# A change to a kernel

A Trainium2 kernel in raw Bass. Each change is traced through the code before it is run; then its result is given, and at the end why.

## The inputs

From the reference program:

~~~python
D_MODEL = 1024
BATCH = 1
SEQ = 128
DEPTH = 2
DEC_BATCH = 1
DEC_SEQ = 128
PAST_LEN = 128
GRID_W = 64
N_EVEN = (DEPTH + 1) // 2
N_ODD = DEPTH // 2
HEAD_DIM = 64
NAT_HEADS = 8
NAT_WIN_H = 8
NAT_WIN_W = 16
DIFF_HEADS = 4
NAT_WIDTH = NAT_HEADS * HEAD_DIM
DIFF_WIDTH = DIFF_HEADS * 2 * HEAD_DIM
EVEN_IN = 3 * NAT_WIDTH + 3 * DIFF_WIDTH
EVEN_OUT = NAT_WIDTH + DIFF_WIDTH
ROPE_THETA = 10000.0
Q_BLOCK = 128
DN_HEADS = 8
DN_DK = 128
DN_DV = 128
DN_QK_WIDTH = DN_HEADS * DN_DK
DN_WIDTH = DN_HEADS * DN_DV
DN_CONV_CH = 2 * DN_QK_WIDTH + DN_WIDTH
DN_CONV = 3
DN_CHUNK = 64
ODD_IN = DN_CONV_CH + 4 * DN_HEADS + DN_WIDTH
N_EXPERTS = 16
N_GROUPS = 4
EXPERTS_PER_GROUP = N_EXPERTS // N_GROUPS
TOP_K = 2
EXPERT_FF = 512
ALPHA = (2 * DEPTH) ** 0.25
BETA = (8 * DEPTH) ** -0.25
EPS = 1e-5
kernel_name = 'nat_diffattn_deltanet_moe_diffusion_step'
F32 = jnp.float32
~~~

The reference program's inputs, by name, type and shape:

~~~text
x_prompt: float32 [1, 128, 1024]
x_sample: float32 [1, 128, 1024]
cache_nat_k: float32 [1, 1, 128, 8, 64]
cache_nat_v: float32 [1, 1, 128, 8, 64]
cache_diff_k: float32 [1, 1, 128, 4, 2, 64]
cache_diff_v: float32 [1, 1, 128, 4, 128]
state_delta: float32 [1, 1, 2, 8, 128, 128]
c: float32 [1, 1024]
c_ctx: float32 [1024]
w_in_even: float32 [1, 1024, 3072]
w_out_even: float32 [1, 1024, 1024]
nat_bias: float32 [1, 8, 15, 31]
diff_lam: float32 [1, 4, 64]
diff_subln: float32 [1, 128]
w_in_odd: float32 [1, 1024, 4128]
conv_odd: float32 [1, 3, 3072]
a_log_odd: float32 [1, 2, 8]
dt_bias_odd: float32 [1, 2, 8]
onorm_odd: float32 [1, 128]
w_out_odd: float32 [1, 1024, 1024]
ada_w: float32 [2, 1024, 6144]
ada_b: float32 [2, 6144]
ln_g: float32 [2, 2, 1024]
ln_b: float32 [2, 2, 1024]
router_w: float32 [1024, 16]
router_b: float32 [16]
moe_wg: float32 [2, 16, 1024, 512]
moe_wu: float32 [2, 16, 1024, 512]
moe_wd: float32 [2, 16, 512, 1024]
~~~

## The kernel

This version passes the check below. Parts that the changes do not touch are left out, as marked.

~~~python
from contextlib import ExitStack
import math
import concourse.bass as bass
from concourse import mybir
P = 128
D = 1024
KC = D // P
T = 256
SLOT = 4096
RING = 6
DEPTH = 2
N_EXP = 16
# ... lines 13 to 20 stand in the diff
LEVELS = 7
# ... lines 22 to 28 left out
for _n, _w in (("ident", 128), ("mean", 128), ("le", 128), ("gt", 128), ("ge", 128), ("lt", 128),
# ... lines 30 to 32 left out
N_CONST = _at
# ... lines 34 to 36 left out
for _n, _w in (("cond", KC * 2), ("ada_b", 192), ("ln_g", 4 * 16), ("ln_b", 4 * 16), ("router", KC * 16),
               ("router_b", 16), ("subln", 1), ("onorm", 1), ("conv", 24 * 3), ("a_log", 16),
               ("dt_bias", 16), ("w_ab", KC * 32)):
# ... lines 40 to 42 left out
def build_program(nc, slots, x_t, consts, even_consts, params, nat_kc, nat_vc, diff_kc, diff_vc, nat_bias, lam_in, state0,
                  y_out, nk_out, nv_out, dk_out, dv_out, st_out):
    ctx = ExitStack()
    with ctx:
        def sb(name, shape):
            return ctx.enter_context(nc.sbuf_tensor(name, shape, F32))
        ring = sb("ring", [P, RING, SLOT])
        res = sb("res", [P, KC, T])
        act_t = sb("act_t", [P, KC, T])
        cst = sb("cst", [P, N_CONST])
        par = sb("par", [P, N_PARAM])
        mod = sb("mod", [P, 192])
# ... lines 55 to 61 stand in the diff
            return cst[:, a:b]
# ... lines 63 to 68 left out
        ident = c_("ident")
        sems = {}
        def S(name):
            if name not in sems:
                sems[name] = ctx.enter_context(nc.semaphore(name))
            return sems[name]
        slot_full = [S(f"slot_full{k}") for k in range(RING)]
        slot_free = [S(f"slot_free{k}") for k in range(RING)]
        mod_v = mod[:, :].rearrange("p (l j c s) -> p l j c s", l=DEPTH, j=6, c=KC)
# ... lines 78 to 85 left out
        cond_t = take(16)
# ... lines 87 to 107 left out
        o_ss = take(16)
# ... lines 109 to 114 stand in the diff
                a_at[0] = 0
            a_at[0] += n
            assert a_at[0] <= 17408, a_at[0]
# ... lines 118 to 162 left out
        for w, f in zip(sets, free_q):
# ... lines 164 to 166 left out
        s0 = act_t[:, :, :].rearrange("p c n -> p (c n)").rearrange("p (d h n) -> p d h n", d=2, h=HEADS)
        def bcast(ap, n):
            return ap.unsqueeze(2).to_broadcast([ap.shape[0], ap.shape[1], n])
# ... lines 170 to 188 stand in the diff
            eng.drain().then_inc(S("phase_done"), 1)
            eng.wait_ge(S("phase_done"), 4 * meet_n[name])
        def at_ring(n0, off=0):
            return (n0 + off) % RING, (n0 + off) // RING
        def wait_slot(eng, n0, off=0, turns=None):
            k, t = at_ring(n0, off)
            if turns is None:
                eng.wait_ge(slot_full[k], 16 * (t + 1))
# ... lines 197 to 221 stand in the diff
            sl = slice(site * 16, site * 16 + 16)
            shift, scale = (mod_v[:, l, j + i].rearrange("p c s -> p (c s)") for i in range(2))
            ch.link(dve.tensor_scalar(scale, scale, 1.0, None, ALU.add))
            ch.link(dve.tensor_tensor(mod_g[:, sl], p_("ln_g")[:, sl], scale, ALU.mult))
            ch.link(dve.tensor_tensor(mod_b[:, sl], p_("ln_b")[:, sl], scale, ALU.mult))
            ch.link(dve.tensor_tensor(mod_b[:, sl], mod_b[:, sl], shift, ALU.add))
        def ln_pe(pe, site):
            for half, (name, src) in enumerate((("ln_mean", res), ("ln_var", act_t))):
                if half == 1:
                    pe.wait_ge(S("ln_sq"), site + 1)
                for c in range(KC):
                    last = pe.matmul(bank[6 + half][:, 0:T], c_("mean"), src[:, c, :], start=(c == 0), stop=(c == KC - 1))
                last.then_inc(S(name), 1)
        def ln_act(act, ch, site):
            act.wait_ge(S("ln_centred"), site + 1)
            act.activation(act_t[:, :, :], res[:, :, :], ACT.Square).then_inc(S("ln_sq"), 1)
# ... lines 238 to 240 left out
            act.activation(t, t, ACT.Exp, scale=-0.5).then_inc(S("ln_rstd"), 1)
        def ln_dve(dve, ch, site):
            dve.wait_ge(S("ln_mean"), site + 1)
            mean = bank[6][:, 0:T].unsqueeze(1).to_broadcast([P, KC, T])
            dve.tensor_tensor(res[:, :, :], res[:, :, :], mean, ALU.subtract).then_inc(S("ln_centred"), 1)
# ... lines 246 to 274 left out
        def second_round(eng, i, n, layer, body, skipped=None):
# ... lines 276 to 281 left out
        def first_slot(eng, i, n, most=2 * T):
# ... lines 283 to 287 left out
        def moe_pe(pe, layer, n0):
# ... lines 289 to 322 left out
            def gate_up_products(n, par, window, wait):
                for m in range(2):
                    k = (n0 + 3 * n + m) % RING
                    if wait:
                        wait_slot(pe, n0, 3 * n + m, wait[0])
# ... lines 328 to 341 left out
            def gate_up(i, n):
                at = first_slot(pe, i, n)
                gate_up_products(n, n % 2, bass.ds(at, P), (i,)).then_inc(S("gu_done"), 1)
                second_round(pe, i, n, L, lambda base: round2(i, n, base))
                pe.wait_ge(S("round2"), nth(i, n) * N_R2 + (N_R2 + 16 * N_R2 * L))
            def round2(i, n, base):
                at = first_slot(pe, i, n, 2 * T - CAP)
                if not (i is None and n == 0):
                    pe.wait_ge(S("he_ready"), nth(i, n) + 16 * L)
                gate_up_products(n, 1 - n % 2, bass.ds(at + CAP, P), None).then_inc(S("round2"), 1)
                wait_slot(pe, n0, 3 * n + 2, i)
# ... lines 353 to 357 left out
            def down(i, n):
                wait_slot(pe, n0, 3 * n + 2, i)
# ... lines 360 to 387 left out
        def moe_act(act, ch, layer, n0):
            L = layer
            act.wait_ge(S("logits"), L + 1)
            act.activation(scores, bank[0][:, 0:32], ACT.Exp, scale=-1.0).then_inc(S("sig_exp"), 1)
            for n in range(4):
                s, q = n // 2, n % 2
                act.wait_ge(S("htok_done"), 4 * L + n + 1)
                act.activation(h_tok[:, s, q * 512:(q + 1) * 512], bank[2 + n][:, :], ACT.Copy).then_inc(S("htok_copied"), 1)
            for c in range(KC):
                act.wait_ge(S("xg_done"), c + 1 + 8 * L)
                act.activation(xg[:, c, 0:512], bank[2 + c % 4][:, :], ACT.Copy).then_inc(S("xg_copied"), 1)
# ... lines 399 to 403 left out
            act.sem_inc(S("y_copied"), 4)
            def silu(i, n):
                act.wait_ge(S("gu_done"), nth(i, n) + (1 + 16 * L))
                act.activation(sg[:, n % 2, :], bank[n % 2][:, :], ACT.Silu).then_inc(S("silu_done"), 1)
                def body(base):
                    act.wait_ge(S("round2"), base + 1)
                    act.activation(sg2, bank[1 - n % 2][:, :], ACT.Silu).then_inc(S("round2"), 1)
                    at = first_slot(act, i, n, 2 * T - CAP)
# ... lines 412 to 417 left out
                for m in range(2):
                    act.sem_inc(slot_free[at_ring(n0, 3 * n + m)[0]], 1)
            def y_copy(i, n):
                at = first_slot(act, i, n)
# ... lines 422 to 427 left out
                act.sem_inc(slot_free[at_ring(n0, 3 * n + 2)[0]], 1)
# ... lines 429 to 441 left out
        def moe_dve(dve, ch, layer, n0):
# ... lines 443 to 524 left out
            def he_product(i, n):
# ... lines 526 to 530 left out
                second_round(dve, i, n, L, body, lambda: dve.sem_inc(S("round2"), N_R2))
# ... lines 532 to 548 left out
        def out_pe(pe, layer, n0):
            for q in range(2):
                k = wait_slot(pe, n0, q)
# ... lines 552 to 559 left out
        def out_dve(dve, ch, layer, n0):
            for q in range(2):
                for b in range(2):
                    dve.wait_ge(S("mix_done"), 4 * layer + 2 * q + b + 1)
                    for o in range(2):
                        for s in range(2):
                            c = 4 * q + 2 * b + o
                            r = res[:, c, s * P:(s + 1) * P]
                            last = dve.scalar_tensor_tensor(r, bank[2 * q + b][:, o * T + s * P:o * T + (s + 1) * P],
                                                            gate_col(layer, 2, c, s), r, ALU.mult, ALU.add)
                dve.sem_inc(slot_free[at_ring(n0, q)[0]], 1)
            ch.link(last)
        BATCHES = [(s, d, hq) for s in range(2) for hq in range(2) for d in range(2)]
        def lev(b2, lv, u):
            return b2 * 2 * (LEVELS - 1) + 2 * (lv - 1) + u + 1
        def delta_pe(pe):
            def tr(i):
# ... lines 577 to 579 left out
                for s in range(2):
# ... lines 581 to 587 stand in the diff
                for c in range(KC):
                    last = pe.matmul(bank[i % 3][:, 0:T], w[:, c, (i % 4) * P:(i % 4 + 1) * P], act_t[:, c, :],
                                     start=(c == 0), stop=(c == KC - 1))
# ... lines 591 to 612 stand in the diff
                last = pe.matmul(bank[7][:, i * 16:i * 16 + 16], c_(m), gv[:, :, d, :], start=True, stop=True)
# ... lines 614 to 616 left out
            for n in range(8):
# ... lines 618 to 620 left out
                for j in range(4):
                    h = 4 * hq + j
                    last = pe.transpose(bank[n % 4][:, j * P:(j + 1) * P],
                                        dqkv[:, s, w * 1024 + h * P:w * 1024 + (h + 1) * P], ident)
# ... lines 625 to 627 left out
            for b2 in range(4):
# ... lines 629 to 643 left out
                for u in range(2):
                    b = 2 * b2 + u
                    w = sets[u]
                    pe.wait_ge(S("xt0_ready"), b + 1)
                    for j in range(4):
# ... lines 649 to 659 stand in the diff
                        if lv == 1:
                            pe.wait_ge(S("x0_copied"), 2 * b2 + u + 1)
                        else:
                            pe.wait_ge(S("x_summed"), lev(b2, lv - 1, u))
# ... lines 664 to 667 left out
                    for u in range(2):
                        w = sets[u]
                        pe.wait_ge(S("ly_copied"), lev(b2, lv, u))
                        if lv == 1:
                            pe.wait_ge(S("at_ready"), 2 * b2 + u + 1)
# ... lines 673 to 675 left out
                        if lv < LEVELS - 1:
# ... lines 677 to 680 left out
                for u in range(2):
# ... lines 682 to 684 left out
                    if s == 1:
                        pe.wait_ge(S("s0_in"), 16)
                        pe.wait_ge(S("x_summed"), lev(b2, LEVELS - 2, u))
# ... lines 688 to 721 left out
            for s in range(2):
                pe.wait_ge(S("do_ready"), s + 1)
                for q in range(2):
                    for j in range(4):
                        c = 4 * q + j
                        last = pe.transpose(bank[2 * s + q][:, j * P:(j + 1) * P],
                                            o_d[:, s, c * P:(c + 1) * P], ident)
# ... lines 729 to 731 left out
            out_pe(pe, 1, OOUT0)
        def delta_act(act, ch):
            ab = ab_raw.rearrange("p (s n) -> p s n", s=2)
            for i in range(24):
# ... lines 736 to 739 left out
                    act.wait_ge(S("conv_sum"), i - 2)
# ... lines 741 to 747 stand in the diff
            act.wait_ge(S("conv_sum"), 24)
            act.activation(conv_o[:, 23 % 3], conv_o[:, 23 % 3], ACT.Silu).then_inc(S("conv_done"), 1)
            for q in range(2):
                for s in range(2):
# ... lines 752 to 758 stand in the diff
            act.activation(beta.rearrange("p (s n) -> p s n", s=2), ab[:, :, 16:32], ACT.Exp, scale=-1.0)\
# ... lines 760 to 763 left out
            act.activation(qk_ss, qk_ss, ACT.Exp, scale=-0.5).then_inc(S("qk_rs"), 1)
# ... lines 765 to 767 left out
            for i, (dst, d) in enumerate(((ev, 0), (ev, 1), (kv, 0), (kv, 1))):
# ... lines 769 to 771 left out
            for n in range(8):
                w, s, hq = n // 4, (n // 2) % 2, n % 2
                act.wait_ge(S("qkt_done"), n + 1)
                act.activation(qk_t[:, w, s, 4 * hq:4 * hq + 4, :], bank[n % 4][:, :].rearrange("p (h n) -> p h n", h=4),
                               ACT.Copy).then_inc(S("qkt_copied"), 1)
            for b2 in range(4):
                for u in range(2):
                    b = 2 * b2 + u
# ... lines 780 to 783 left out
                for u in range(2):
                    b = 2 * b2 + u
                    w = sets[u]
                    act.wait_ge(S("x0_done"), b + 1)
# ... lines 788 to 796 stand in the diff
                        act.activation(w["Y"], bank[3 * u][:, :].rearrange("p (h n) -> p h n", h=4), ACT.Copy)\
                           .then_inc(S("ly_copied"), 1)
                for u in range(2):
                    b = 2 * b2 + u
                    s, d, hq = BATCHES[b]
                    if s == 0:
# ... lines 803 to 805 left out
                        act.activation(st_stage[:, u], bank[3 * u + 1][:, :].rearrange("p (h n) -> p h n", h=4), ACT.Copy)\
# ... lines 807 to 809 left out
            act.activation(o_ss, o_ss, ACT.Exp, scale=-0.5).then_inc(S("o_rs"), 1)
            for s in range(2):
                for q in range(2):
                    act.wait_ge(S("dot_done"), 2 * s + q + 1)
                    act.activation(act_t[:, 4 * q:4 * q + 4, s * P:(s + 1) * P],
                                   bank[2 * s + q][:, :].rearrange("p (h n) -> p h n", h=4), ACT.Copy,
                                   scale=p_("onorm")).then_inc(S("dot_copied"), 1)
            act.wait_ge(S("dot_copied"), 4)
            act.sem_inc(S("dot_banks_free"), 1)
        def delta_pool(pool, ch):
# ... lines 820 to 833 left out
            for b2 in range(4):
# ... lines 835 to 850 left out
                for lv in range(LEVELS):
                    for u in range(2):
# ... lines 853 to 855 left out
                        if lv == 0:
                            pool.wait_ge(S("lt_ready"), b + 1)
                            ch.link(pool.tensor_tensor(w["XT"], w["LT"], mask4(lvl[:, d, 0]), ALU.mult))
                            pool.tensor_tensor(w["XT"], w["XT"], mask4(ident), ALU.add).then_inc(S("xt0_ready"), 1)
                        else:
                            if lv >= 2:
                                pool.wait_ge(S("ly_done"), lev(b2, lv - 1, u))
                            pool.tensor_tensor(w["LM"], w["LT"], mask4(lvl[:, d, lv]), ALU.mult).then_inc(S("lm_ready"), 1)
# ... lines 864 to 870 left out
                if b2 < 2:
                    for u in range(2):
                        st_out_dma(2 * b2 + u)
            pool.wait_ge(S("state_out0"), 32)
            pool.wait_ge(S("state_out1"), 32)
        def delta_dve(dve, ch):
# ... lines 877 to 882 left out
            for i in range(24):
# ... lines 884 to 888 left out
                ch.link(dve.scalar_tensor_tensor(y, z[:, :, 1:129], cw[:, i, 1:2], y, ALU.mult, ALU.add))
# ... lines 890 to 897 stand in the diff
            ch.link(dve.tensor_tensor(xv, ab[:, :, 0:16], p_("dt_bias").unsqueeze(1).to_broadcast([P, 2, 16]), ALU.add))
# ... lines 899 to 906 left out
                              negA.unsqueeze(1).to_broadcast([P, 2, 16]), ALU.mult).then_inc(S("g_ready"), 1)
# ... lines 908 to 913 stand in the diff
                ch.link(dve.tensor_tensor(dsq, qk, qk, ALU.mult))
# ... lines 915 to 928 left out
            for b2 in range(4):
                for u in range(2):
                    b = 2 * b2 + u
# ... lines 932 to 936 left out
                    dve.tensor_tensor(w["AT"], w["DT"], ps(3 * u + 2), ALU.mult).then_inc(S("at_ready"), 1)
# ... lines 938 to 945 stand in the diff
                        if lv < LEVELS - 1:
                            ch.link(dve.tensor_tensor(w["X"], w["X"], ps(3 * u + 2), ALU.add))
                        dve.tensor_tensor(w["XT"], w["XT"], ps(3 * u + 1), ALU.add).then_inc(S("x_summed"), 1)
                        dve.wait_ge(S("x_summed"), lev(b2, lv, u))
                for u in range(2):
                    b = 2 * b2 + u
                    s, d, hq = BATCHES[b]
                    w = sets[u]
                    if s == 1:
# ... lines 955 to 958 left out
                        oo = o_d[:, s, 512 * hq:512 * hq + 512].rearrange("p (h n) -> p h n", h=4)
# ... lines 960 to 964 left out
                    dve.sem_inc(S("xt_final"), 1)
                for u in range(2):
                    b = 2 * b2 + u
# ... lines 968 to 971 left out
                for u in range(2):
                    b = 2 * b2 + u
# ... lines 974 to 976 left out
                    oo = o_d[:, s, 512 * hq:512 * hq + 512].rearrange("p (h n) -> p h n", h=4)
# ... lines 978 to 980 left out
                        ch.link(dve.tensor_tensor(oo, oo, ps(3 * u), ALU.add))
# ... lines 982 to 988 stand in the diff
            ch.link(dve.tensor_reduce(o_ss, dsq.rearrange("p (h n) -> p h n", h=16), AX, ALU.add))
            dve.tensor_scalar(o_ss, o_ss, 1.0 / P, EPS, ALU.mult, ALU.add).then_inc(S("o_ss"), 1)
            dve.wait_ge(S("o_rs"), 1)
            for s in range(2):
                oo = o_d[:, s, :].rearrange("p (h n) -> p h n", h=8)
                ch.link(dve.tensor_tensor(oo, oo, bcast(o_ss[:, s * 8:s * 8 + 8], P), ALU.mult))
                dve.tensor_tensor(o_d[:, s, :], o_d[:, s, :], dgate[:, s, :], ALU.mult).then_inc(S("do_ready"), 1)
            out_dve(dve, ch, 1, OOUT0)
        PAIRS = [(kind, s, c) for kind in range(2) for s in range(2) for c in range(4)]
        @block.tensor
# ... lines 999 to 1012 stand in the diff
                for c in range(KC):
# ... lines 1014 to 1019 stand in the diff
                col = (0, 512, 1536, 2048)[wi]
                if n >= 2:
                    pe.wait_ge(S("ht_copied"), n - 1)
                for j in range(4):
                    last = pe.transpose(bank[4 + n % 2][:, j * P:(j + 1) * P], qkv[:, s, col + j * P:col + (j + 1) * P], ident)
                last.then_inc(S("ht_done"), 1)
            pe.wait_ge(S("ht_copied"), 8)
            pe.wait_ge(S("even_in"), 112)
            def sc(p):
                kind, s, c = PAIRS[p]
                if p >= 2:
                    pe.wait_ge(S("exp_done"), 2 * (p - 1))
                for j in range(2):
                    bk = bank[p % 2 + 6 * j]
# ... lines 1034 to 1036 left out
                    last = pe.matmul(bk[:, 0:P], q, heads_t[r, 2 * kind + 1, s, c, :], start=True, stop=not biased_)
                    if biased_:
                        last = pe.matmul(bk[:, 0:P], ident, bias[:, 2 * c + j, :], start=False, stop=True)
                    if s == 1:
                        cache = nkc if kind == 0 else dkc
                        last = pe.matmul(bk[:, P:2 * P], q, cache[r, c, :], start=True, stop=True)
# ... lines 1043 to 1073 left out
                last.then_inc(S("pv_done"), 1)
# ... lines 1075 to 1088 stand in the diff
                if kind == 1:
                    pe.wait_ge(S("o_normed"), 1)
                for j in range(4):
                    last = pe.transpose(bank[g][:, j * P:(j + 1) * P], o_tok[:, s, kind * 512 + j * P:kind * 512 + (j + 1) * P], ident)
                last.then_inc(S("ot_done"), 1)
            pe.wait_ge(S("ot_copied"), 4)
            out_pe(pe, 0, EOUT0)
# ... lines 1096 to 1098 left out
            moe_pe(pe, 0, MOE0)
# ... lines 1100 to 1106 left out
            moe_pe(pe, 1, MOE1)
# ... lines 1108 to 1110 left out
            for s in range(2):
                for q in range(2):
                    for j in range(4):
                        last = pe.transpose(bank[2 * s + q][:, j * P:(j + 1) * P], res[:, 4 * q + j, s * P:(s + 1) * P], ident)
                    last.then_inc(S("yt_done"), 1)
        @block.scalar
        def _(act):
# ... lines 1118 to 1125 stand in the diff
                q, s = n // 2, n % 2
                if q in (3, 4) and s == 1:
                    continue
                act.wait_ge(S("proj_done"), n + 1)
                dst = qkv[:, s, q * 512:(q + 1) * 512]
                act.activation(dst, bank[n % 4][:, :], ACT.Copy, scale=(0.125 if q in (0, 3) else 1.0))\
                   .then_inc(S("proj_act"), 1)
                act.wait_ge(S("proj_act"), 1 + len([m for m in range(n) if not (m // 2 in (3, 4) and m % 2 == 1)]))
# ... lines 1134 to 1140 stand in the diff
                wi, s = n // 2, n % 2
                act.wait_ge(S("ht_done"), n + 1)
                act.activation(heads_t[:, wi, s], bank[4 + n % 2][:, :].rearrange("p (c n) -> p c n", c=4), ACT.Copy)\
                   .then_inc(S("ht_copied"), 1)
            def ptc(p):
# ... lines 1146 to 1150 left out
                act.activation(probs_t[:, p % 2].rearrange("p j n -> p (j n)")[:, 0:n], bank[2 + p % 2][:, 0:n], ACT.Copy)\
                   .then_inc(S("pt_copied"), 1)
            def oc(g):
                kind, s = g // 2, g % 2
                act.wait_ge(S("pv_done"), 4 * g + 4)
                act.activation(o_tok[:, s, kind * 512:(kind + 1) * 512], bank[4][:, :], ACT.Copy)\
                   .then_inc(S("o_copied"), 1)
            for p in range(18):
                if p < 16:
# ... lines 1160 to 1163 left out
                    for j in range(2):
                        act.wait_ge(S("max_done"), 2 * p + j + 1)
# ... lines 1166 to 1173 stand in the diff
                    oc((p - 2) // 4)
            act.wait_ge(S("o_ms"), 1)
            ch.link(act.activation(rms[:, 0:8], rms[:, 0:8], ACT.Ln))
            act.activation(rms[:, 0:8], rms[:, 0:8], ACT.Exp, scale=-0.5).then_inc(S("o_rms"), 1)
            for g in range(2):
                act.wait_ge(S("ot_done"), g + 1)
                act.activation(act_t[:, 0:4, g * P:(g + 1) * P], bank[g][:, :].rearrange("p (c n) -> p c n", c=4), ACT.Copy)\
                   .then_inc(S("ot_copied"), 1)
            for g in range(2):
                act.wait_ge(S("ot_done"), g + 3)
                act.activation(act_t[:, 4:8, g * P:(g + 1) * P], bank[2 + g][:, :].rearrange("p (c n) -> p c n", c=4),
                               ACT.Copy, scale=sub_g).then_inc(S("ot_copied"), 1)
# ... lines 1186 to 1188 left out
            moe_act(act, ch, 0, MOE0)
# ... lines 1190 to 1196 left out
            moe_act(act, ch, 1, MOE1)
# ... lines 1198 to 1200 left out
            for g in range(4):
                s, q = g // 2, g % 2
                act.wait_ge(S("yt_done"), g + 1)
                act.activation(y_tok[:, s, q * 512:(q + 1) * 512], bank[g][:, :], ACT.Copy).then_inc(S("y_ready"), 1)
        @block.vector
# ... lines 1206 to 1214 stand in the diff
# ... lines 1215 to 1218 left out
# ... lines 1219 to 1230 stand in the diff
                t1 = rope_1.rearrange("p (h n) -> p h n", h=8)
# ... lines 1232 to 1241 left out
                if q == 3:
# ... lines 1243 to 1249 stand in the diff
            def mxp(p):
# ... lines 1251 to 1255 left out
                                      AX, ALU.max, negate=True).then_inc(S("max_done"), 1)
# ... lines 1257 to 1264 stand in the diff
                kind, s, c = PAIRS[q]
# ... lines 1266 to 1285 left out
            for s in range(2):
# ... lines 1287 to 1293 stand in the diff
            meet(dve, "dve")
            ln_dve(dve, ch, 0)
            meet(dve, "dve")
            moe_dve(dve, ch, 0, MOE0)
# ... lines 1298 to 1304 left out
            moe_dve(dve, ch, 1, MOE1)
            meet(dve, "dve")
            ln_dve(dve, ch, 3)
            meet(dve, "dve")
# ... lines 1309 to 1317 stand in the diff
                    sp.dma_start(ring[:, k, :], slots[bass.ds(turn * RING + (RING + k), 1)].rearrange("a p n -> (a p) n")).then_inc(slot_full[k], 16)
        @block.gpsimd
        def _(pool):
            ch = Chain(pool, "pool_step")
# ... lines 1322 to 1336 stand in the diff
            meet(pool, "pool")
# ... lines 1338 to 1351 left out
def shape_constants():
    import numpy as np
# ... lines 1354 to 1357 left out
    lv = []
# ... lines 1359 to 1374 left out
    out["rank4"] = np.broadcast_to(4.0 - np.arange(4), (P, 4))
    out["rank16"] = np.broadcast_to(16.0 - np.arange(16), (P, 16))
    return [np.ascontiguousarray(np.concatenate([np.asarray(out[n], f) for n in names], 1)) for names in (CONST_W, EVEN_W)]
def kernel(**inputs):
    import numpy as np
    import concourse.bacc as bacc
    from concourse.bass_utils import run_bass_kernel_spmd as run
    a = {k: np.asarray(v) for k, v in inputs.items()}
    def rows(w, n):
        k, m = w.shape
        return w.reshape(k // P, P, m // n, n).transpose(2, 1, 0, 3).reshape(m // n, P, (k // P) * n)
    def feat(v):
        v = v.reshape(v.shape[:-1] + (-1, P))
        return np.moveaxis(v, -1, 0)
    def moe_slots(l):
        g = np.stack([np.stack([rows(a["moe_wg"][l, e], FF)[0], rows(a["moe_wu"][l, e], FF)[0],
                                rows(a["moe_wd"][l, e], D)[0]]) for e in range(N_EXP)])
# ... lines 1392 to 1400 stand in the diff
        return np.broadcast_to(v.reshape(1, -1), (P, v.size))
    par = {
        "cond": feat(np.stack([a["c_ctx"], a["c"][0]])).transpose(0, 2, 1).reshape(P, -1),
        "ada_b": np.repeat(feat(a["ada_b"]).reshape(P, 96), 2, axis=1),
        "ln_g": np.repeat(feat(a["ln_g"]).reshape(P, 32), 2, axis=1),
        "ln_b": np.repeat(feat(a["ln_b"]).reshape(P, 32), 2, axis=1),
        "router": rows(a["router_w"], 16)[0],
# ... lines 1408 to 1413 left out
        "w_ab": rows(np.ascontiguousarray(w_odd[:, 3072:3104]), 32)[0],
    }
    params = np.ascontiguousarray(np.concatenate([par[n] for n in PARAM_W], 1))
# ... lines 1417 to 1420 left out
    consts, even_consts = shape_constants()
# ... lines 1422 to 1440 left out
~~~

## The check

Each version is built for the chip and then run in the instruction-level simulator with its race detector on. The run must end, and the outputs must be finite and agree with the reference within bounds. A version can fail by a data race, a semaphore race, a deadlock, NaN or inf, wrong values, a read of memory that it has not written, or a refusal by the build. The simulator fills memory that was never written with NaN and refuses most reads of bytes that still belong to an earlier tile.

## Change 1, to the kernel above

~~~diff
--- before.py
+++ after.py
@@ -13,8 +13,11 @@
 FF = 512
 FC = FF // P
 HEADS = 8
-ADA_A, EIN0, ADA_B, EOUT0, MOE0, OIN0, ADA_C, OOUT0, MOE1, N_SLOTS = 0, 4, 10, 22, 24, 72, 80, 88, 90, 138
-SLOTS_FIRST, SLOTS_EVEN, SLOTS_ODD = 4, 12, 8
+EIN0, EOUT0, MOE0, OIN0, OOUT0, MOE1, N_SLOTS = 4, 22, 24, 72, 88, 90, 138
+ADA_SLOTS = (list(range(4)) + [EIN0 + 2 * q + 1 for q in range(6)] + [EIN0 + 12 + q for q in range(6)]
+             + [OIN0 + 2 * q + 1 for q in range(8)])
+POOL_JOBS = (0, 2, 10, 11, 12, 13, 14)
+ADA_FIRST, ADA_PROJ, ADA_EVEN, N_ADA = 4, 10, 16, 24
 CAP = 128
 ALPHA = (2 * DEPTH) ** 0.25
 EPS = 1e-5
@@ -55,7 +58,8 @@
         small = sb("small", [P, 680])
         arena = sb("arena", [P, 17408])
         flags = ctx.enter_context(nc.sbuf_tensor("flags", [P, 2, N_EXP], mybir.dt.int32))
-        ada_row = sb("ada_row", [2, 512])
+        ones = sb("ones", [P, 1])
+        ada_prod = sb("ada_prod", [P, 512])
         bank = [ctx.enter_context(nc.psum_tensor(f"bank{i}", [P, 512], F32)) for i in range(8)]
         def c_(name):
             a, b = CONST_W[name]
@@ -109,6 +113,7 @@
         ab_raw = take(64)
         rstd = arena[:, 0:T]
         o_d = sb("o_delta", [P, 2, 1024])
+        ada_acc = o_d[:, :, :].rearrange("p b (s n) -> p b s n", s=2)
         a_at = [0]
         def ar(n, reset=False):
             if reset:
@@ -170,19 +175,14 @@
         block = ctx.enter_context(nc.Block())
         class Chain:
             def __init__(self, eng, name):
-                self.eng, self.sem, self.n, self.off = eng, S(name), 0, None
+                self.eng, self.sem, self.n = eng, S(name), 0
             def link(self, ins):
                 ins.then_inc(self.sem, 1)
                 self.n += 1
-                self.eng.wait_ge(self.sem, self.n if self.off is None else self.off + self.n)
-            def enter(self, i, per):
-                self.off = i * per
-                self.mark = self.n
-                self.per = per
-            def leave(self, times):
-                assert self.n - self.mark == self.per, self.n - self.mark
-                self.off = None
-                self.n = self.mark + times * self.per
+                self.eng.wait_ge(self.sem, self.n)
+            def post(self, ins):
+                ins.then_inc(self.sem, 1)
+                self.n += 1
         meet_n = {}
         def meet(eng, name):
             meet_n[name] = meet_n.get(name, 0) + 1
@@ -197,25 +197,53 @@
             else:
                 eng.wait_ge(slot_full[k], turns * 16 + 16 * (t + 1))
             return k
-        def ada_rows(pe, n0, q, job, bk):
-            k = wait_slot(pe, n0, q)
+        def ada_wait(eng, job):
+            eng.wait_ge(S("ada_by_dve"), job + 1)
+            if job in POOL_JOBS:
+                eng.wait_ge(S("ada_by_pool"), POOL_JOBS.index(job) + 1)
+        def ada_part(eng, ch, streams, job, chunks=range(KC)):
+            k, t = at_ring(ADA_SLOTS[job])
             w = ring[:, k, :].rearrange("p (c n) -> p c n", c=KC)
+            if chunks[0] == 0:
+                eng.wait_ge(slot_full[k], 16 * (t + 1))
+                if job >= 2:
+                    eng.wait_ge(S("ada_sums"), job - 1)
+            for c in chunks:
+                for s in streams:
+                    acc, col = ada_acc[:, job % 2, s, :], cond_t[:, 2 * c + s:2 * c + s + 1]
+                    if c == 0:
+                        ins = eng.tensor_scalar(acc, w[:, c, :], col, None, ALU.mult)
+                    elif eng is nc.gpsimd:
+                        ch.link(eng.tensor_scalar(ada_prod[:, :], w[:, c, :], col, None, ALU.mult))
+                        ins = eng.tensor_tensor(acc, acc, ada_prod[:, :], ALU.add)
+                    else:
+                        ins = eng.scalar_tensor_tensor(acc, w[:, c, :], col, acc, ALU.mult, ALU.add)
+                    if c == KC - 1 and s == streams[-1]:
+                        ins.then_inc(S("ada_by_pool" if eng is nc.gpsimd else "ada_by_dve"), 1)
+                    elif c < KC - 1 and s == streams[0] and len(streams) == 2:
+                        ch.post(ins)
+                    else:
+                        ch.link(ins)
+            if 1 in streams and chunks[-1] == KC - 1:
+                ada_wait(eng, job)
+                eng.sem_inc(slot_free[k], 1)
+        def ada_dve(dve, ch, job, chunks=range(KC)):
+            ada_part(dve, ch, (0,) if job in POOL_JOBS else (0, 1), job, chunks)
+        def ada_pool(pool, ch, first, end):
+            for job in range(first, end):
+                if job in POOL_JOBS:
+                    ada_part(pool, ch, (1,), job)
+        def ada_sum(pe, job, bk):
+            ada_wait(pe, job)
             if job >= 1:
                 pe.wait_ge(S("ada_stored"), job)
-            for c in range(KC):
-                last = pe.matmul(bk[0:2, :], cond_t[:, 2 * c:2 * c + 2], w[:, c, :], start=(c == 0), stop=(c == KC - 1))
-            last.then_inc(S("ada_rows"), 1)
-        def ada_columns(pe, job, bk):
-            pe.wait_ge(S("ada_copied"), job + 1)
             for m in range(4):
-                last = pe.transpose(bk[:, 2 * m:2 * m + 2], ada_row[0:2, m * P:(m + 1) * P], ident[0:2, 0:2])
-            last.then_inc(S("ada_columns"), 1)
-        def ada_copy(act, n0, q, job, bk):
-            act.wait_ge(S("ada_rows"), job + 1)
-            act.activation(ada_row[:, :], bk[0:2, :], ACT.Copy).then_inc(S("ada_copied"), 1)
-            act.sem_inc(slot_free[at_ring(n0, q)[0]], 1)
+                for s in range(2):
+                    last = pe.matmul(bk[:, 2 * m + s:2 * m + s + 1], ada_acc[:, job % 2, s, m * P:(m + 1) * P], ones[:, :],
+                                     start=True, stop=True)
+            last.then_inc(S("ada_sums"), 1)
         def ada_store(dve, job, bk):
-            dve.wait_ge(S("ada_columns"), job + 1)
+            dve.wait_ge(S("ada_sums"), job + 1)
             sl = slice(8 * job, 8 * job + 8)
             dve.tensor_tensor(mod[:, sl], bk[:, 0:8], p_("ada_b")[:, sl], ALU.add).then_inc(S("ada_stored"), 1)
         def fold_norm(dve, ch, site, l, j):
@@ -581,7 +609,7 @@
                     last = pe.transpose(bank[4 + i % 2][:, s * P:(s + 1) * P], conv_o[:, i % 3, s, :], ident)
                 last.then_inc(S("tok_done"), 1)
             for i in range(24):
-                k = wait_slot(pe, OIN0, i // 4)
+                k = wait_slot(pe, OIN0, 2 * (i // 4))
                 if i >= 3:
                     pe.wait_ge(S("z_copied"), i - 2)
                 w = ring[:, k, :].rearrange("p (c n) -> p c n", c=KC)
@@ -591,22 +619,26 @@
                 last.then_inc(S("z_done"), 1)
                 if i >= 2:
                     tr(i - 2)
+                if i % 4 == 3 and i >= 7:
+                    ada_sum(pe, ADA_EVEN + i // 4 - 1, bank[6])
             tr(22)
             tr(23)
             pe.wait_ge(S("z_copied"), 24)
             for q in range(2):
-                k = wait_slot(pe, OIN0, 6 + q)
+                k = wait_slot(pe, OIN0, 2 * (6 + q))
                 w = ring[:, k, :].rearrange("p (c n) -> p c n", c=KC)
                 for s in range(2):
                     for c in range(KC):
                         last = pe.matmul(bank[2 * q + s][:, :], act_t[:, c, s * P:(s + 1) * P], w[:, c, :],
                                          start=(c == 0), stop=(c == KC - 1))
                     last.then_inc(S("dg_done"), 1)
+                ada_sum(pe, ADA_EVEN + 5 + q, bank[5])
             for s in range(2):
                 for c in range(KC):
                     last = pe.matmul(bank[6][:, s * 32:s * 32 + 32], act_t[:, c, s * P:(s + 1) * P],
                                      p_("w_ab")[:, c * 32:c * 32 + 32], start=(c == 0), stop=(c == KC - 1))
             last.then_inc(S("ab_done"), 1)
+            ada_sum(pe, N_ADA - 1, bank[5])
             pe.wait_ge(S("g_ready"), 1)
             gv = g_tok.rearrange("p (s d h) -> p s d h", s=2, d=2)
             for i, (m, d) in enumerate((("le", 0), ("ge", 1), ("gt", 0), ("lt", 1))):
@@ -649,11 +681,6 @@
                         last = pe.transpose(bank[3 * u][:, j * P:(j + 1) * P], w["XT"][:, j, :], ident)
                     last.then_inc(S("x0_done"), 1)
                 for lv in range(1, LEVELS):
-                    if lv in (2, 4):
-                        q = 2 * b2 + lv // 2 - 1
-                        ada_rows(pe, ADA_C, q, SLOTS_FIRST + SLOTS_EVEN + q, bank[6])
-                    if lv in (3, 5):
-                        ada_columns(pe, SLOTS_FIRST + SLOTS_EVEN + 2 * b2 + (lv - 1) // 2 - 1, bank[7])
                     for u in range(2):
                         w = sets[u]
                         pe.wait_ge(S("lm_ready"), lev(b2, lv, u))
@@ -741,7 +768,7 @@
                 act.activation(zpad[:, i % 3, :, 1:129], bank[i % 3][:, 0:T].rearrange("p (s n) -> p s n", s=2),
                                ACT.Copy).then_inc(S("z_copied"), 1)
                 if i % 4 == 3:
-                    act.sem_inc(slot_free[at_ring(OIN0, i // 4)[0]], 1)
+                    act.sem_inc(slot_free[at_ring(OIN0, 2 * (i // 4))[0]], 1)
                 if i >= 1:
                     act.wait_ge(S("conv_sum"), i)
                     act.activation(conv_o[:, (i - 1) % 3], conv_o[:, (i - 1) % 3], ACT.Silu).then_inc(S("conv_done"), 1)
@@ -752,7 +779,7 @@
                     act.wait_ge(S("dg_done"), 2 * q + s + 1)
                     act.activation(dgate[:, s, q * 512:(q + 1) * 512], bank[2 * q + s][:, :], ACT.Silu)\
                        .then_inc(S("dg_copied"), 1)
-                act.sem_inc(slot_free[at_ring(OIN0, 6 + q)[0]], 1)
+                act.sem_inc(slot_free[at_ring(OIN0, 2 * (6 + q))[0]], 1)
             act.wait_ge(S("sp_abs"), 1)
             ch.link(act.activation(sp_b, sp_b, ACT.Exp, scale=-1.0))
             act.activation(sp_b, sp_b, ACT.Ln, bias=1.0).then_inc(S("sp_ln"), 1)
@@ -788,9 +815,6 @@
                     act.activation(w["X"], bank[3 * u][:, :].rearrange("p (h n) -> p h n", h=4), ACT.Copy)\
                        .then_inc(S("x0_copied"), 1)
                 for lv in range(1, LEVELS):
-                    if lv in (2, 4):
-                        q = 2 * b2 + lv // 2 - 1
-                        ada_copy(act, ADA_C, q, SLOTS_FIRST + SLOTS_EVEN + q, bank[6])
                     for u in range(2):
                         w = sets[u]
                         act.wait_ge(S("ly_done"), lev(b2, lv, u))
@@ -890,8 +914,15 @@
                 dve.scalar_tensor_tensor(y, z[:, :, 2:130], cw[:, i, 2:3], y, ALU.mult, ALU.add).then_inc(S("conv_sum"), 1)
                 if i >= 3:
                     to_tok(i - 3)
+                ada_dve(dve, ch, ADA_EVEN + i // 4, range(2 * (i % 4), 2 * (i % 4) + 2))
+                if i % 4 == 1 and i >= 9:
+                    ada_store(dve, ADA_EVEN + i // 4 - 2, bank[6])
             for i in range(21, 24):
                 to_tok(i)
+            ada_store(dve, ADA_EVEN + 4, bank[6])
+            for q in range(6, 8):
+                ada_dve(dve, ch, ADA_EVEN + q)
+                ada_store(dve, ADA_EVEN + q - 1, bank[5])
             dve.wait_ge(S("ab_done"), 1)
             ch.link(dve.tensor_copy(ab, bank[6][:, 0:64].rearrange("p (s n) -> p s n", s=2)))
             xv = sp_x.rearrange("p (s n) -> p s n", s=2)
@@ -908,6 +939,7 @@
             ch.link(dve.tensor_scalar(beta, beta, 1.0, None, ALU.add))
             ch.link(dve.reciprocal(beta, beta))
             ch.link(dve.tensor_scalar(nbeta, beta, -1.0, None, ALU.mult))
+            ada_store(dve, N_ADA - 1, bank[5])
             dve.wait_ge(S("tok_copied"), 24)
             for s in range(2):
                 qk = dqkv[:, s, 0:2048]
@@ -938,8 +970,6 @@
                 for u in range(2):
                     dve.wait_ge(S("x0_copied"), 2 * b2 + u + 1)
                 for lv in range(1, LEVELS):
-                    if lv in (3, 5):
-                        ada_store(dve, SLOTS_FIRST + SLOTS_EVEN + 2 * b2 + (lv - 1) // 2 - 1, bank[7])
                     for u in range(2):
                         w = sets[u]
                         dve.wait_ge(S("dx_done"), lev(b2, lv, u))
@@ -982,7 +1012,7 @@
                     if s == 0:
                         dve.wait_ge(S("st_ready"), b + 1)
                     dve.sem_inc(S("batch_end"), 1)
-            dve.wait_ge(S("ada_stored"), SLOTS_FIRST + SLOTS_EVEN + SLOTS_ODD)
+            dve.wait_ge(S("ada_stored"), N_ADA)
             fold_norm(dve, ch, 2, 1, 3)
             for s in range(2):
                 ch.link(dve.tensor_tensor(dsq[:, s * 1024:(s + 1) * 1024], o_d[:, s, :], o_d[:, s, :], ALU.mult))
@@ -999,14 +1029,13 @@
         def _(pe):
             pe.wait_ge(S("params_in"), 16)
             pe.wait_ge(S("consts_in"), 16)
-            pe.wait_ge(S("cond_ready"), 1)
-            for q in range(SLOTS_FIRST):
-                ada_rows(pe, ADA_A, q, q, bank[q % 2])
-                ada_columns(pe, q, bank[2 + q % 2])
+            pe.wait_ge(S("ones_set"), 1)
+            for q in range(ADA_FIRST):
+                ada_sum(pe, q, bank[6])
             meet(pe, "pe")
             for n in range(12):
                 q, s = n // 2, n % 2
-                k = wait_slot(pe, EIN0, q)
+                k = wait_slot(pe, EIN0, 2 * q)
                 w = ring[:, k, :].rearrange("p (c n) -> p c n", c=KC)
                 if n >= 4:
                     pe.wait_ge(S("proj_copied"), n - 3)
@@ -1014,6 +1043,9 @@
                     last = pe.matmul(bank[n % 4][:, :], act_t[:, c, s * P:(s + 1) * P], w[:, c, :],
                                      start=(c == 0), stop=(c == KC - 1))
                 last.then_inc(S("proj_done"), 1)
+                if s == 1 and q >= 1:
+                    ada_sum(pe, ADA_FIRST + q - 1, bank[6])
+            ada_sum(pe, ADA_PROJ - 1, bank[6])
             pe.wait_ge(S("proj_copied"), 12)
             for n in range(8):
                 wi, s = n // 2, n % 2
@@ -1075,14 +1107,12 @@
             for p in range(18):
                 if p < 16:
                     sc(p)
-                if p < SLOTS_EVEN:
-                    ada_rows(pe, ADA_B, p, SLOTS_FIRST + p, bank[5])
                 if 1 <= p < 17:
                     pt(p - 1)
                 if p >= 2:
                     pv(p - 2)
-                if p < SLOTS_EVEN:
-                    ada_columns(pe, SLOTS_FIRST + p, bank[5])
+                if p % 2 == 1 and 3 <= p < 15:
+                    ada_sum(pe, ADA_PROJ + (p - 3) // 2, bank[5])
             for g in range(4):
                 kind, s = g // 2, g % 2
                 pe.wait_ge(S("o_copied"), 4)
@@ -1118,8 +1148,8 @@
             ch = Chain(act, "act_step")
             act.wait_ge(S("params_in"), 16)
             act.activation(cond_t, p_("cond"), ACT.Silu).then_inc(S("cond_ready"), 1)
-            for q in range(SLOTS_FIRST):
-                ada_copy(act, ADA_A, q, q, bank[q % 2])
+            act.wait_ge(S("x_in"), 16)
+            act.activation(res[:, :, :], act_t[:, :, :], ACT.Copy, scale=ALPHA).then_inc(S("alpha_x"), 1)
             meet(act, "act")
             act.activation(lam_w[:, 0:2], lam_w[:, 0:2], ACT.Exp).then_inc(S("lam_exp"), 1)
             for n in range(12):
@@ -1134,7 +1164,7 @@
                 act.wait_ge(S("proj_copied"), n) if n else None
                 act.sem_inc(S("proj_copied"), 1)
                 if s == 1:
-                    act.sem_inc(slot_free[at_ring(EIN0, q)[0]], 1)
+                    act.sem_inc(slot_free[at_ring(EIN0, 2 * q)[0]], 1)
                 if s == 0 and q in (1, 2, 4, 5):
                     act.sem_inc(S("kv_out_ready"), 1)
             for n in range(8):
@@ -1166,8 +1196,6 @@
                         act.activation(probs[:, p % 2, j, 0:nk], bank[p % 2 + 6 * j][:, 0:nk], ACT.Exp,
                                        bias=mx[:, 2 * p + j:2 * p + j + 1],
                                        accum_out=sums[:, 2 * p + j:2 * p + j + 1]).then_inc(S("exp_done"), 1)
-                if p < SLOTS_EVEN:
-                    ada_copy(act, ADA_B, p, SLOTS_FIRST + p, bank[5])
                 if 1 <= p < 17:
                     ptc(p - 1)
                 if p >= 2 and (p - 2) % 4 == 3:
@@ -1206,9 +1234,14 @@
         def _(dve):
             ch = Chain(dve, "dve_step")
             dve.wait_ge(S("params_in"), 16)
-            for q in range(SLOTS_FIRST):
-                ada_store(dve, q, bank[2 + q % 2])
-            dve.wait_ge(S("ada_stored"), SLOTS_FIRST)
+            dve.memset(ones[:, :], 1.0).then_inc(S("ones_set"), 1)
+            dve.wait_ge(S("cond_ready"), 1)
+            for q in range(ADA_FIRST):
+                ada_dve(dve, ch, q)
+                if q >= 1:
+                    ada_store(dve, q - 1, bank[6])
+            ada_store(dve, ADA_FIRST - 1, bank[6])
+            dve.wait_ge(S("ada_stored"), ADA_FIRST)
             ch.link(dve.tensor_scalar(mod_v[:, 0, 1], mod_v[:, 0, 1], 1.0, None, ALU.add))
             for i, name in enumerate(("ln_g", "ln_b")):
                 ch.link(dve.tensor_scalar(ln_scaled[:, 64 * i:64 * i + 48], p_(name)[:, 0:48], ALPHA, None, ALU.mult))
@@ -1219,12 +1252,17 @@
             ch.link(dve.tensor_tensor(rope_1[:, 0:128].rearrange("p (a n) -> p a n", a=2), lamp[:, :, 0], lamp[:, :, 1], ALU.mult))
             ch.link(dve.tensor_reduce(lam_w[:, 0:2], rope_1[:, 0:128].rearrange("p (a n) -> p a n", a=2), AX, ALU.add))
             dve.wait_ge(S("x_in"), 16)
-            dve.wait_ge(S("pool_step"), 1)
+            dve.wait_ge(S("alpha_x"), 1)
             av = act_t[:, :, :].rearrange("p c (s n) -> p (c s) n", s=2)
             ch.link(dve.tensor_tensor(av, av, bcast(mod_v[:, 0, 1].rearrange("p c s -> p (c s)"), P), ALU.mult))
             ch.link(dve.tensor_tensor(av, av, bcast(mod_v[:, 0, 0].rearrange("p c s -> p (c s)"), P), ALU.add))
             meet(dve, "dve")
-            for q in (3, 4):
+            for q in range(6):
+                ada_dve(dve, ch, ADA_FIRST + q)
+                if q >= 1:
+                    ada_store(dve, ADA_FIRST + q - 1, bank[6])
+                if q not in (3, 4):
+                    continue
                 n = 2 * q + 1
                 dve.wait_ge(S("proj_done"), n + 1)
                 src = bank[n % 4][:, :].rearrange("p (h a b n) -> p h a b n", h=8, a=2, b=2)
@@ -1243,7 +1281,8 @@
                     ch.link(dve.tensor_scalar(dst, dst, 0.125, None, ALU.mult))
                 dve.wait_ge(S("proj_copied"), n)
                 dve.sem_inc(S("proj_copied"), 1)
-                dve.sem_inc(slot_free[at_ring(EIN0, q)[0]], 1)
+                dve.sem_inc(slot_free[at_ring(EIN0, 2 * q)[0]], 1)
+            ada_store(dve, ADA_PROJ - 1, bank[6])
             dve.wait_ge(S("lam_exp"), 1)
             ch.link(dve.tensor_tensor(lam_w[:, 2:3], lam_w[:, 1:2], lam_w[:, 0:1], ALU.subtract))
             ch.link(dve.tensor_scalar(lam_w[:, 3:4], lam_w[:, 2:3], -(0.8 - 0.6 * math.exp(0.0)), None, ALU.add))
@@ -1257,8 +1296,10 @@
             for p in range(17):
                 if p < 16:
                     mxp(p)
-                if 1 <= p <= SLOTS_EVEN:
-                    ada_store(dve, SLOTS_FIRST + p - 1, bank[5])
+                if p < 12:
+                    ada_dve(dve, ch, ADA_PROJ + p // 2, range(4 * (p % 2), 4 * (p % 2) + 4))
+                if p % 2 == 0 and 4 <= p < 16:
+                    ada_store(dve, ADA_PROJ + (p - 4) // 2, bank[5])
                 if p < 1:
                     continue
                 q = p - 1
@@ -1287,7 +1328,7 @@
                 oh = o_tok[:, s, 512:1024].rearrange("p (h n) -> p h n", h=4)
                 ch.link(dve.tensor_tensor(oh, oh, bcast(rms[:, 4 * s:4 * s + 4], P), ALU.mult))
             dve.sem_inc(S("o_normed"), 1)
-            dve.wait_ge(S("ada_stored"), SLOTS_FIRST + SLOTS_EVEN)
+            dve.wait_ge(S("ada_stored"), ADA_EVEN)
             fold_norm(dve, ch, 0, 0, 3)
             fold_norm(dve, ch, 1, 1, 0)
             out_dve(dve, ch, 0, EOUT0)
@@ -1309,9 +1350,10 @@
         @block.sync
         def _(sp):
             sp.dma_start(par[:, :], params).then_inc(S("params_in"), 16)
-            sp.dma_start(cst[:, :], consts).then_inc(S("consts_in"), 16)
             for k in range(RING):
                 sp.dma_start(ring[:, k, :], slots[k]).then_inc(slot_full[k], 16)
+                if k == ADA_FIRST - 1:
+                    sp.dma_start(cst[:, :], consts).then_inc(S("consts_in"), 16)
             with sp.Fori(0, N_SLOTS // RING - 1) as turn:
                 for k in range(RING):
                     sp.wait_ge(slot_free[k], turn + 1)
@@ -1322,15 +1364,17 @@
             pool.dma_start(act_t[:, :, :], x_t).then_inc(S("x_in"), 16)
             for dst, src in ((nkc, nat_kc), (nvc, nat_vc), (dkc, diff_kc), (dvc, diff_vc), (bias, nat_bias), (lam_p, lam_in), (even_c, even_consts)):
                 pool.dma_start(dst, src).then_inc(S("even_in"), 16)
-            pool.wait_ge(S("x_in"), 16)
-            ch.link(pool.tensor_scalar(res[:, :, :], act_t[:, :, :], ALPHA, None, ALU.mult))
+            pool.wait_ge(S("cond_ready"), 1)
+            ada_pool(pool, ch, 0, ADA_FIRST)
             pool.wait_ge(S("even_in"), 112)
             pool.wait_ge(S("consts_in"), 16)
             ch.link(pool.tensor_tensor(bias, bias, ec_("window").unsqueeze(1).to_broadcast([P, 8, P]), ALU.add))
             meet(pool, "pool")
+            ada_pool(pool, ch, ADA_FIRST, ADA_PROJ)
             pool.wait_ge(S("kv_out_ready"), 4)
             for w, out in ((1, nk_out), (2, nv_out), (4, dk_out), (5, dv_out)):
                 pool.dma_start(out, qkv[:, 0, w * 512:(w + 1) * 512]).then_inc(S("out_done"), 16)
+            ada_pool(pool, ch, ADA_PROJ, ADA_EVEN)
             pool.wait_ge(S("out_done"), 64)
             meet(pool, "pool")
             ln_pool(pool, ch, 0)
@@ -1392,9 +1436,15 @@
         return g.reshape(3 * N_EXP, P, SLOT)
     w_odd = a["w_in_odd"][0]
     ada = np.concatenate([rows(a["ada_w"][l], 512) for l in range(DEPTH)], 0)
-    slots = np.concatenate([ada[0:4], rows(a["w_in_even"][0], 512), ada[4:16], rows(a["w_out_even"][0], 512), moe_slots(0),
-                            rows(np.concatenate([w_odd[:, :3072], w_odd[:, 3104:]], 1), 512), ada[16:24],
-                            rows(a["w_out_odd"][0], 512), moe_slots(1)], 0)
+    order = {}
+    for at, block in ((MOE0, moe_slots(0)), (MOE1, moe_slots(1)), (EOUT0, rows(a["w_out_even"][0], 512)),
+                      (OOUT0, rows(a["w_out_odd"][0], 512))):
+        order.update({at + i: w for i, w in enumerate(block)})
+    for at, block in ((EIN0, rows(a["w_in_even"][0], 512)),
+                      (OIN0, rows(np.concatenate([w_odd[:, :3072], w_odd[:, 3104:]], 1), 512))):
+        order.update({at + 2 * i: w for i, w in enumerate(block)})
+    order.update(dict(zip(ADA_SLOTS, ada)))
+    slots = np.stack([order[i] for i in range(N_SLOTS)])
     x = np.stack([a["x_prompt"][0], a["x_sample"][0]])
     x_t = np.ascontiguousarray(x.reshape(2, P, KC, P).transpose(3, 2, 0, 1).reshape(P, KC, T))
     def rep(v):
~~~

### Trace

1. Hunks in order.
   - Constants: `ADA_SLOTS` interleaves ada weights with the projection slots. `POOL_JOBS` and the limits 4, 10, 16, 24 are new.
   - Buffers: `ones` [P,1] and `ada_prod` [P,512] replace `ada_row`. `ada_acc` views `o_d`.
   - `Chain`: `enter` and `leave` go, `post` comes.
   - Helpers: `ada_wait`, `ada_part`, `ada_dve`, `ada_pool`, `ada_sum`. Semaphores `ada_by_dve`, `ada_by_pool`, `ada_sums`.
   - `delta_pe`, `delta_act`, `delta_dve`: slots at `OIN0 + 2*q`, sums in banks 6 and 5, old level-loop ada work removed.
   - PE: first four sums in bank 6, projection sums in bank 6, attention sums in bank 5.
   - ACT: `res` from `act_t` with `alpha_x`. DVE: `ones_set`, ada jobs, stores. SP: `consts` after slot 3. Pool: ada jobs.
   - Host: `order` builds `slots`.

2. Slot map. ADA_SLOTS is 0..3, then 5,7,...,15, then 16..21, then 73,75,...,87: 24 entries. Even projections take 4,6,...,14, and odd ones 72,74,...,86. EOUT 22-23, MOE 24-71, OOUT 88-89 and MOE1 90-137 fill the rest, so `order[i] for i in range(138)` has every key once.

3. Space. `ada_prod` costs 2048 bytes per partition, as `ada_row` did by reservation, so growth is only `ones`. The whole total cannot be formed because `cst` is partly left out.

4. Does `ada_part` order its accumulator? For two streams, c=0, s=0 is posted and s=1 linked, so the wait covers both counts. At c=7, s=0 is linked and s=1 carries `ada_by_dve`. With one stream, c=0..6 are each linked. On Pool the product is linked before `acc + ada_prod`. Each RAW on one engine therefore has a completion wait, which the Trainium skill (VectorE, the DRAIN section) demands. The scalar operand is [P,1] fp32 in SBUF, which is legal.

5. Who reuses `ada_acc[job % 2]`? Job 2 waits `ada_sums` >= 1, the sum of job 0; job 15 waits >= 14, the sum of job 13. Slot release follows `ada_wait`, so both readers have finished. A Pool job is freed by Pool alone (`1 in streams`), and other jobs by DVE alone: one increment per slot. `o_d` is first written as delta output after `ada_store(dve, N_ADA - 1, bank[5])`, which itself waits for the last sum. Holds in the printed lines.

6. Is `ada_sum` right? lhsT is [128,128] and `ones` is [128,1], so output is [128,1] in column 2m+s. All eight have start=True and no group stays open; `first_mm` clears bits and leaves the other columns' data. Column 8*job + 2m + s agrees with `mod`. `ones_set` precedes the reads.

7. Start phase. DVE does job 0, job 1, store 0, job 2 (sums >= 1), store 1, job 3 (sums >= 2), stores 2 and 3. PE sum 1 needs `ada_stored` >= 1, given by store 0. Pool's jobs 0 and 2 wait only for slot, `cond_ready` and sums >= 1. No cycle. ACT reads `act_t` after `x_in`, and DVE overwrites it only after `alpha_x` >= 1.

8. Projection phase, can it lock? DVE q=1 does job 5 from slot 7 (slot 1 freed) and store 4 waits sums >= 5, given by PE after n=3. At q=3, job 7 from slot 11 needs slot 5 freed by job 4; store 6 needs sums >= 7 after n=7, where PE needs `proj_copied` >= 4. At q=5, job 9 takes slot 15 and store 8 needs sums >= 9 after n=11, with `proj_copied` >= 8, supplied by DVE after n=7. It runs on.

9. Who guards bank 6 at the end of that phase? PE issues `ada_sum(pe, ADA_PROJ - 1, bank[6])`, job 9, so `ada_sums` becomes 10. DVE then runs `ada_store(dve, ADA_PROJ - 1, bank[6])`, which waits for 10, reads `bk[:, 0:8]` and raises `ada_stored` to 10. PE goes on: `pe.wait_ge(S("proj_copied"), 12)`, eight transposes into banks 4 and 5, `ht_copied` 8, `even_in` 112, then `sc(0)`. There `bk = bank[p % 2 + 6 * j]` with p=0, j=1 is bank 6, and `pe.matmul(bk[:, 0:P], ...)` writes columns 0..127, over the eight columns DVE reads.

10. Does any of those waits imply the store? `proj_copied` 12 consists of ten ACT increments and two DVE ones. The last DVE one is in the q=4 turn, before job 9 and its store. `ht_copied` comes from ACT, which takes `ht_done` and no DVE event. `even_in` is DMA. `sc` waits `exp_done` only for p >= 2. The next wait on `ada_stored` >= 10 is in the sum of job 10, at p=3, after bank 6 was overwritten. The three left-out lines in `sc` sit between `bk` and the matmul, where `r`, `q` and `biased_` must be defined; no printed line orders the pair. So a DVE read and a PE write of the same bank and same columns are unordered. The Trainium skill (PSUM, bank collisions) says such accesses need a semaphore by bank and quadrant.

11. Attention phase. Job 10 is summed at p=3 and stored at DVE p=4; job 12 at DVE p=4 needs sums >= 11, given by PE p=3, whose `pv(1)` needs only DVE's earlier turns. Bank 5 is free after `ht_copied` 8. Last sum is job 15 at p=13, store at DVE p=14. This one is clean.

12. Delta phase. Sums 16..20 use bank 6 at i=7,11,...,23. Sum 21 in bank 5 waits `ada_stored` >= 21, and store 20 comes after `to_tok(23)` on DVE, so bank 5's old reader is done; the same wait frees bank 6 for the `w_ab` product. In contrast to step 10, the chain is present here.

13. Remaining: calls to `enter` or `leave`, if any, stand in left-out lines. `eng is nc.gpsimd` assumes that the block passes the same object; neither can be settled here.

14. Weighing. Slots, counts and arithmetic agree, and no deadlock appears. The missing edge between `ada_store` of job 9 and `sc(0)` on bank 6 exists in every schedule, even if the store usually finishes earlier in time. A detector working from semaphore ordering should report it. Forecast: a data race on bank 6.

Verdict before the run: it fails with a data race (chance of passing: 14 in 100).

### Result

The version failed with a data race.

~~~text
PsumBankConflict: PSUM bank conflict (core 0): PE WRITE(bank6) and the earlier DVE READ(bank6) both use PSUM bank 6, partitions 0-31, and nothing orders them: the earlier instruction is DVE instruction #178 and engine PE is only synchronized with DVE instructions through #177.
Prior Instruction I-7099 : DVE TensorTensor wait:S[ada_sums]>=10 out=[dt.float32@mod_set+72:[[192, 128], [1, 8]]] in=[dt.float32@bank6_set:[[512, 128], [1, 8]], dt.float32@par_set+88:[[842, 128], [1, 8]]] op=AluOpType.add  update:S[ada_stored]++1
Current Instruction I-316 :  PE Matmult out=[dt.float32@bank6_set:[[512, 128], [1, 128]]] in=[dt.float32@arena_set+1121280:[[17408, 64], [1, 128]], dt.float32@arena_set+1120256:[[17408, 64], [1, 128]]] start_tensor_calc=True stop_tensor_calc=True tile_size=(64, 128) tile_position=(64, 0)  update:S[score_done]++1
~~~

## Trying a fix

Steps 9 and 10 found this. DVE #178, waiting `ada_sums` >= 10, is job 9's `ada_store` reading `bank[6]`; I-316, raising `score_done`, is the score matmul writing columns 0..127. PE, synchronized only through #177, needs `ada_stored` >= 10 before `sc(0)`.

~~~diff
--- before.py
+++ after.py
@@ -1057,4 +1057,5 @@
                 last.then_inc(S("ht_done"), 1)
             pe.wait_ge(S("ht_copied"), 8)
+            pe.wait_ge(S("ada_stored"), ADA_PROJ)
             pe.wait_ge(S("even_in"), 112)
             def sc(p):
~~~

`ADA_PROJ` is 10, the count after job 9's store, so every score matmul follows that read. The store needs only `ada_sums` 10, which PE raises earlier, so the wait closes no cycle. No buffer grows. Bank 5 after job 23 probably has its order from left-out DVE-to-PE waits in the delta phase. Faults hidden behind this one, chiefly in left-out lines or overlapping views, remain the main risk. Chance of passing: 77 in 100.

The patched version passed the check.

The pass confirms that ordering PE behind the tenth store closes the conflict and that the wait adds no deadlock; the patched version was not run on a chip. It cures the fault. The `sc(0)` product into bank 0 now waits too, so its overlap with the store is given up, while the transposes stay ahead of the wait. The forecast's order for bank 5 after job 23 was a guess at left-out lines, and the check reported nothing there. No printed line shows another place to mend.

## Why change 1 failed

Two engines that use one PSUM bank and quadrant need a semaphore between them, as the message reports and the Trainium skill's PSUM page asks. A wait on the event that lets a reader start says nothing of its end. Before the change the projection phase had no ada work, and bank 6 had no such reader. On a chip an overlap would raise `PSUM_COLLISION`, with possible wrong data; PE first does the transposes and waits for ACT copies, and whether the two would meet was not run.

The trace in hindsight. The forecast was right, and steps 9 and 10 decided it. One count is false: step 9 says "eight transposes into banks 4 and 5", but the loops over n in range(8) and j in range(4) issue 32 transposes in eight groups. Step 7 also says too much with "wait only for": Pool's jobs 0 and 2 each end in `ada_wait`, which also waits for `ada_by_dve` (1 and 3) before the slot is freed. That closes no cycle, because Pool raises `ada_by_pool` before it waits. The result settles that the left-out lines in `sc` before the matmul held no wait that ordered the pair. The pass of the patched version, with one added wait, also leaves no checked fault in the attention and delta phases (steps 11 and 12) or in the doubts of step 13. Steps 3 and 13 rested on left-out lines.

To carry over. When a change puts new PSUM work in a bank that a later phase reuses, check the last reader after the loop: the next writer on PE must be ordered after that reader's completion, by a wait on the reader's own semaphore or on one raised after it has completed. A wait on the semaphore that merely let the reader start does not do this.
